# A change to a kernel

A Trainium2 kernel in Tile. Each change is traced through the code before it is run; then its result is given, and at the end why.

## The inputs

From the reference program:

~~~python
D_MODEL = 1024
BATCH = 1
SEQ = 1024
DEPTH = 1
CHUNK = 64
HEAD_DIM = 64
CONV_GROUPS = 8
CONV_DIM = CONV_GROUPS * HEAD_DIM
RWKV_HEADS = 8
RWKV_DIM = RWKV_HEADS * HEAD_DIM
MIX_DIM = CONV_DIM + RWKV_DIM
CONV_K = 3
DECAY_RANK = 64
ICLR_RANK = 64
GATE_RANK = 160
D_FF = 2816
RWKV_COLS = 3 * RWKV_DIM + DECAY_RANK + ICLR_RANK + GATE_RANK
IN_COLS = 3 * CONV_DIM + RWKV_COLS
RMS_EPS = 1e-6
GN_EPS = HEAD_DIM * 1e-5
PLE_DIM = 256
SWA_HEADS = 8
SWA_KV_HEADS = 2
SWA_GROUP = SWA_HEADS // SWA_KV_HEADS
WINDOW = 128
SWA_BLOCK = WINDOW
FOX_HEADS = 8
FOX_BLOCK = 128
D_FF_2 = 4 * D_MODEL
N_BRANCH = 2
SWA_Q = SWA_HEADS * HEAD_DIM
SWA_KV = SWA_KV_HEADS * HEAD_DIM
FOX_W = FOX_HEADS * HEAD_DIM
GATE_W = N_BRANCH * D_MODEL
SPLIT_POINTS = tuple(np.cumsum([SWA_Q, SWA_KV, SWA_KV, FOX_W, FOX_W, FOX_W, FOX_HEADS]).tolist())
D_IN = SPLIT_POINTS[-1] + GATE_W
_drawn_inputs = setup_inputs
def setup_inputs(seed=0):
    out = dict(first_inputs(seed))
    for name, value in second_inputs(seed + 1).items():
        if name != "x":
            out[name + "_2"] = value
    return out
def setup_inputs(seed=0):
    import zlib
    import numpy as np
    out = dict(_drawn_inputs(seed))
    spreads = {}
    factors = {'w2': 3.13,
     'a0': 3.302,
     'k_k': 5.714,
     'k_a': 5.447,
     'lnx_w': 5.952,
     'lnx_b': 8.0,
     'post_mix_g': 3.338,
     'pre_ffn_g': 3.315,
     'ffn_conv_b': 5.706,
     'post_ffn_g': 4.714,
     'g_mix_2': 8.0,
     'swa_sinks_2': 8.0,
     'g_mlp_2': 4.219,
     'g_ple_2': 8.0,
     'g_final_2': 2.878}
    for name, (base, spread) in spreads.items():
        noise = np.random.default_rng([zlib.crc32(name.encode()), seed]).standard_normal(out[name].shape)
        drawn = base * np.exp(spread * noise) if base else spread * noise
        out[name] = __import__('jax').numpy.asarray(drawn.astype(out[name].dtype))
    for name, factor in factors.items():
        out[name] = (out[name] * factor).astype(out[name].dtype)
    return out
~~~

## The kernel

This version passes the check below. Parts that the changes do not touch are left out, as marked.

~~~python
import math
from contextlib import ExitStack
import numpy as np
import concourse.bass as bass
import concourse.tile as tile
from concourse import mybir
from concourse.masks import make_identity
from concourse._compat import with_exitstack
F32 = mybir.dt.float32
F32R = mybir.dt.float32r
AF = mybir.ActivationFunctionType
ALU = mybir.AluOpType
AX = mybir.AxisListType
PSUM = bass.MemoryType.PSUM
D = 1024
NB = 8
H = 512
DC = math.exp(-0.5)
NEG = -1.0e30
CH1 = (5, 5, 4, 4, 4)
CH2 = (5, 5, 5, 5, 4, 4, 4)
BUFS = dict(am=2, q=10, t=49, tg=4, mt=1, pr=1, nm=1, hst=2, xs=2, hw=2, wc=3, cd=2, sm=12, m4=8, edge=16)
PBUFS = dict(mm=4, sp=1, sc=2, sy=1)
class VecMap:
    def __init__(self, table):
        self.n, self.at = 0, {}
        for name, cols in table:
            self.at[name] = self.n
            self.n += cols
VM = VecMap((
# ... lines 31 to 35 left out
class Tiles:
    def __init__(self, pool, bufs):
        self.pool, self.bufs = pool, bufs
    def __call__(self, tag, shape, dt=F32, name=None):
        return self.pool.tile(shape, dt, tag=tag, name=name or tag, bufs=self.bufs[tag])
class Kernel:
    def __init__(self, ctx, tc, vec):
        nc = self.nc = tc.nc
        e = ctx.enter_context
        c = self.const = e(tc.tile_pool(name="const", bufs=1))
        self.wp = e(tc.tile_pool(name="wp", bufs=2))
        self.tiny_pool = e(tc.tile_pool(name="tiny", bufs=2))
        self.a = Tiles(e(tc.tile_pool(name="act", bufs=1)), BUFS)
        self.p = Tiles(e(tc.tile_pool(name="psum", bufs=1, space=PSUM)), PBUFS)
        self.dp = e(tc.tile_pool(name="dram", bufs=1, space=bass.MemoryType.DRAM))
        self.vec = c.tile([128, VM.n], F32, name="vec")
        nc.sync.dma_start(out=self.vec, in_=vec)
        self.ident = c.tile([128, 128], F32, name="ident")
        make_identity(nc, self.ident)
        self.ones = c.tile([128, 128], F32R, name="ones_r")
        nc.vector.tensor_scalar(out=self.ones, in0=self.ident, scalar1=0.0, scalar2=1.0, op0=ALU.mult, op1=ALU.add)
    def t(self, name, dt=F32, tag="t"):
        return self.a(tag, [128, H], dt, name)
    def q(self, name, dt=F32, shape=(128, 1024)):
        return self.a("q", list(shape), dt, name)
    def ps(self, tag, shape=(128, H), name=None):
        return self.p(tag, list(shape), F32, name or "ps_" + tag)
    def pair(self, tag="t", name="pr"):
        if tag == "q":
            x = self.q(name + "q", F32R, (128, 2, H))
            return x[:, 0], x[:, 1]
        return self.t(name + "h", F32R), self.t(name + "l", F32R)
    def dram(self, name, blocks):
        return self.dp.tile([blocks, 128, 1024], F32, name=name)
    def vc(self, name, i):
        c = VM.at[name] + i
        return self.vec[:, c:c + 1]
    def load(self, src, hf, name="ld", tag="t"):
        x = self.t(name, tag=tag)
        self.nc.sync.dma_start(out=x, in_=src[:, hs(hf)])
        return x
    def split(self, src, pair):
        self.nc.scalar.copy(out=pair[0], in_=src)
        self.nc.vector.tensor_tensor(out=pair[1], in0=src, in1=pair[0], op=ALU.subtract)
    def load_w(self, wd, m, kb=8, cols=128):
        nc = self.nc
        raw = self.wp.tile([128, kb, cols], F32, tag="wr", name="wr")
        hi = self.wp.tile([128, kb, cols], F32R, tag="wh", name="wh")
        lo = self.wp.tile([128, kb, cols], F32R, tag="wl", name="wl")
        nc.sync.dma_start(out=raw, in_=wd[m])
        nc.scalar.copy(out=hi, in_=raw)
        nc.vector.tensor_tensor(out=lo, in0=raw, in1=hi, op=ALU.subtract)
        return hi, lo
    def mm3(self, w, x, hf, kb, cols=128, c0=0, n=H):
        ps = self.ps("mm")[:cols, :n]
        for j in range(kb):
            xh, xl = x[j][hf]
            for i, (a, b) in enumerate(((w[0], xh), (w[0], xl), (w[1], xh))):
                self.nc.tensor.matmul(
                    ps, lhsT=a[:, j, :cols], rhs=b[:, c0:c0 + n],
                    start=j == 0 and i == 0, stop=j == kb - 1 and i == 2)
        return ps
    def dense(self, wd, m, x, kb=8, halves=(0, 1), cols=128):
        w = self.load_w(wd, m, kb, cols)
        for hf in halves:
            yield hf, self.mm3(w, x, hf, kb, cols)
    def newton_rsqrt(self, v, q):
        nc = self.nc
        s, y, u = [self.tiny_pool.tile([128, 16], F32, tag=f"tiny{i}", name=f"tiny{i}")[:, :q] for i in range(1, 4)]
        nc.scalar.activation(out=s, in_=v, func=AF.Sqrt)
        nc.vector.reciprocal(y, s)
        nc.vector.tensor_tensor(out=u, in0=y, in1=y, op=ALU.mult)
        nc.vector.tensor_tensor(out=u, in0=u, in1=v, op=ALU.mult)
        nc.vector.tensor_scalar(out=u, in0=u, scalar1=-0.5, scalar2=1.5, op0=ALU.mult, op1=ALU.add)
        nc.vector.tensor_tensor(out=y, in0=y, in1=u, op=ALU.mult)
        return y
    def bcast_rsqrt(self, src, scale, add, op1=ALU.add, tag="t"):
        nc = self.nc
        n = src.shape[-1]
        q = n // 32
        r = self.t("rs", tag=tag)[:, :n]
        nc.vector.transpose(out=r, in_=src)
        v = self.tiny_pool.tile([128, 16], F32, tag="tiny0", name="tiny0")[:, :q]
        nc.vector.tensor_scalar(
            out=v, in0=r.rearrange("p (a b) -> p a b", b=32)[:, :, 0:1].rearrange("p a b -> p (a b)"),
            scalar1=scale, scalar2=add, op0=ALU.mult, op1=op1)
        y = self.newton_rsqrt(v, q)
        nc.vector.transpose(
            out=r.rearrange("p (a b) -> p a b", b=32),
            in_=y.rearrange("p (a b) -> p a b", b=1).to_broadcast([128, q, 32]))
        return r
    def part_sum(self, x, lhs, tag="t", ptag="sp"):
        n = x.shape[-1]
        pr = self.t("smh", F32R, tag)[:, :n], self.t("sml", F32R, tag)[:, :n]
        self.split(x, pr)
        ps = self.ps(ptag)[:, :n]
        self.nc.tensor.matmul(ps, lhsT=lhs, rhs=pr[0], start=True, stop=False)
        self.nc.tensor.matmul(ps, lhsT=lhs, rhs=pr[1], start=False, stop=True)
        return ps
    def rstd(self, srcs):
        nc = self.nc
        n = srcs[0].shape[-1]
        acc = None
        for s in srcs:
            sq = self.t("sq")[:, :n]
            nc.scalar.activation(out=sq, in_=s, func=AF.Square)
            if acc is not None:
                nc.vector.tensor_tensor(out=sq, in0=acc, in1=sq, op=ALU.add)
            acc = sq
        return self.bcast_rsqrt(self.part_sum(acc, self.ones), 1.0 / D, 1e-6)
    def norm_to(self, src, gname):
        nc = self.nc
        r = self.rstd(src)
        out = []
        for j in range(NB):
            x = self.t("xn")
            nc.vector.scalar_tensor_tensor(
                out=x, in0=src[j], scalar=self.vc(gname, j), in1=r, op0=ALU.mult, op1=ALU.mult)
            pr = self.pair(name="x")
            self.split(x, pr)
            out.append(pr)
        return out
    def norm_add(self, src, gname, res_d, hf):
        nc = self.nc
        r = self.rstd(src)
        for j in range(NB):
            x = self.load(res_d[j], hf, "res")
            nc.vector.scalar_tensor_tensor(
                out=src[j], in0=src[j], scalar=self.vc(gname, j), in1=r, op0=ALU.mult, op1=ALU.mult)
            nc.vector.tensor_tensor(out=src[j], in0=src[j], in1=x, op=ALU.add)
    def spill(self, src, dst, hf):
        for j in range(NB):
            self.nc.scalar.dma_start(out=dst[j][:, hs(hf)], in_=src[j])
    def load_pairs(self, srcs, hf, name="y"):
        out = []
        for s in srcs:
            x = self.load(s, hf)
            pr = self.pair(name=name)
            self.split(x, pr)
            out.append(pr)
        return out
def hs(hf):
    return slice(H * hf, H * hf + H)
def halves(x0, x1):
    return [list(p) for p in zip(x0, x1)]
def one(x, hf):
    return [{hf: p} for p in x]
class Mixer:
    def __init__(self, k, a, ya_d, yb_d):
        self.k, self.w, self.ya_d, self.yb_d = k, a, ya_d, yb_d
        nc = k.nc
        c = k.const
        self.d = {n: k.dram("d_" + n, 4) for n in ("sig", "aa", "g", "k", "r", "v")}
        self.d_l = k.dp.tile([8, 2, 16, 32, 32], F32, name="d_l")
        self.d_m = k.dp.tile([8, 2, 16, 8, 4, 32], F32, name="d_m")
        self.d_n = k.dp.tile([8, 4, 32, 32, 8], F32, name="d_n")
        self.hst = {}
        self.omu = c.tile([128, 15], F32, name="omu")
        self.oka = c.tile([128, 4], F32, name="oka")
        for t, n, name in ((self.omu, 15, "shift_mu"), (self.oka, 4, "k_a")):
            v = k.vec[:, VM.at[name]:VM.at[name] + n]
            nc.vector.tensor_scalar(out=t, in0=v, scalar1=-1.0, scalar2=1.0, op0=ALU.mult, op1=ALU.add)
        bo = k.t("bo")[:, 0:128]
        nc.vector.memset(bo, 0.0)
        nc.vector.memset(bo[0:64, 0:64], 1.0)
        nc.vector.memset(bo[64:128, 64:128], 1.0)
        self.bone = c.tile([128, 128], F32R, name="bone")
        nc.vector.tensor_copy(self.bone, bo)
        self.bavg = c.tile([128, 128], F32R, name="bavg")
        nc.vector.tensor_scalar(out=self.bavg, in0=bo, scalar1=1.0 / 64, scalar2=None, op0=ALU.mult)
        self.cmask = c.tile([128, H], F32, name="cmask")
        nc.vector.memset(self.cmask, 1.0)
        nc.vector.memset(self.cmask[:, 0:449:64], 0.0)
        self.amask = c.tile([128, 128], F32, name="amask")
        nc.gpsimd.memset(self.amask, 1.0)
        for p in (0, 64):
            for c0, base in ((0, -1), (64, 0)):
                blk = self.amask[p:p + 64, c0:c0 + 64]
                nc.gpsimd.affine_select(
                    out=blk, in_=blk, pattern=[[1, 64]], compare_op=ALU.is_ge, fill=0.0, base=base,
                    channel_multiplier=-1)
        self.minit = c.tile([128, 8, 32], F32, name="minit")
        nc.vector.memset(self.minit, 0.0)
        for r in range(4):
            nc.vector.memset(
                self.minit[32 * r:32 * r + 32].rearrange("p a b -> p (a b)")[:, r:r + 7 * 36 + 1:36], 1.0)
    def mix(self, blocks, mc, rows=128):
        k = self.k
        nc = k.nc
        prev = None
        mu = k.vc("shift_mu", mc)[:rows]
        for hf, ps in blocks:
            o = k.t("mix")
            nc.scalar.activation(out=o[:rows], in_=ps, func=AF.Copy, scale=self.omu[:rows, mc:mc + 1])
            nc.vector.scalar_tensor_tensor(
                out=o[:rows, 1:], in0=ps[:, :-1], scalar=mu, in1=o[:rows, 1:], op0=ALU.mult, op1=ALU.add)
            if prev is not None:
                nc.vector.scalar_tensor_tensor(
                    out=o[:rows, 0:1], in0=prev, scalar=mu, in1=o[:rows, 0:1], op0=ALU.mult, op1=ALU.add)
            else:
                prev = k.a("m4", [128, 1], name="edge")[:rows]
                nc.scalar.copy(out=prev, in_=ps[:, H - 1:H])
            yield hf, o
    def lora(self, xn):
        k, w = self.k, self.w
        nc = k.nc
        wa, g0, g1 = {}, {}, {}
        for hf, t in self.mix(k.dense(w["w_in1"], 24, xn), 12):
            nc.scalar.activation(out=t[0:64], in_=t[0:64], func=AF.Tanh)
            wa[hf] = t
        for hf, t in self.mix(k.dense(w["w_in1"], 25, xn), 13):
            nc.scalar.activation(out=t, in_=t, func=AF.Sigmoid)
            g0[hf] = t
        for hf, t in self.mix(k.dense(w["w_in1t"], 0, xn, cols=32), 14, rows=32):
            nc.scalar.activation(out=t[:32], in_=t[:32], func=AF.Sigmoid)
            g1[hf] = t
        ws = [k.t(n) for n in ("wa_w", "g2a_w", "g2b_w")]
        nc.sync.dma_start(out=ws[0], in_=w["w2a2"])
        nc.sync.dma_start(out=ws[1], in_=w["g2a"])
        nc.sync.dma_start(out=ws[2][:32], in_=w["g2b"])
        for hf in range(2):
            for j in range(4):
                js = slice(128 * j, 128 * j + 128)
                for kind, name in enumerate(("sig", "aa", "g")):
                    ps = k.ps("sp", name="psl")
                    o = k.t("lo")
                    if kind < 2:
                        r = slice(64 * kind, 64 * kind + 64)
                        nc.tensor.matmul(ps, lhsT=ws[0][r, js], rhs=wa[hf][r], start=True, stop=True)
                        nc.scalar.activation(out=o, in_=ps, func=AF.Sigmoid, bias=k.vc(("w0", "a0")[kind], j))
                    else:
                        nc.tensor.matmul(ps, lhsT=ws[1][:, js], rhs=g0[hf], start=True, stop=False)
                        nc.tensor.matmul(ps, lhsT=ws[2][:32, js], rhs=g1[hf][:32], start=False, stop=True)
                        nc.scalar.copy(out=o, in_=ps)
                    nc.scalar.dma_start(out=self.d[name][j][:, hs(hf)], in_=o)
    def krv(self, j, xn):
        for n, b in (("k", 1), ("r", 0), ("v", 2)):
            for hf, t in self.mix(self.k.dense(self.w["w_in1"], 12 + 4 * b + j, xn), 4 * b + j):
                self.k.nc.scalar.dma_start(out=self.d[n][j][:, hs(hf)], in_=t)
    def conv(self, j, xn):
        k, w = self.k, self.w["w_in1"]
        nc = k.nc
        z, o = k.q("cz"), k.q("co")
        for hf, ps in k.dense(w, j, xn):
            nc.scalar.copy(out=z[:, hs(hf)], in_=ps)
        for hf, ps in k.dense(w, 8 + j, xn):
            nc.vector.tensor_tensor(out=z[:, hs(hf)], in0=z[:, hs(hf)], in1=ps, op=ALU.mult)
        cw = lambda i: k.vc("conv_a_w", 4 * i + j)
        nc.scalar.activation(out=o, in_=z, func=AF.Copy, scale=cw(2))
        nc.vector.scalar_tensor_tensor(
            out=o[:, 1:], in0=z[:, :-1], scalar=cw(1), in1=o[:, 1:], op0=ALU.mult, op1=ALU.add)
        nc.vector.scalar_tensor_tensor(
            out=o[:, 2:], in0=z[:, :-2], scalar=cw(0), in1=o[:, 2:], op0=ALU.mult, op1=ALU.add)
        for hf, ps in k.dense(w, 4 + j, xn):
            nc.vector.tensor_tensor(out=o[:, hs(hf)], in0=o[:, hs(hf)], in1=ps, op=ALU.mult)
        nc.scalar.dma_start(out=self.ya_d[j], in_=o)
    def pre(self, u):
        k = self.k
        nc = k.nc
        j, hf = u
        ui = 2 * j + hf
        d = self.d
        ch = lambda ap: ap.rearrange("p (c t) -> p c t", t=64)
        sig = k.load(d["sig"][j], hf, "sig")
        kt = k.load(d["k"][j], hf, "kt")
        aa = k.load(d["aa"][j], hf, "aa")
        rt = k.load(d["r"][j], hf, "rt")
        vt = k.load(d["v"][j], hf, "vt")
        cum = k.t("cum")
        nc.vector.tensor_tensor_scan(
            out=cum, data0=self.cmask, data1=sig, initial=0.0, op0=ALU.mult, op1=ALU.add)
        W, Wi = k.t("W"), k.t("Wi")
        nc.scalar.activation(out=W, in_=cum, func=AF.Exp, scale=-DC)
        nc.scalar.activation(out=Wi, in_=cum, func=AF.Exp, scale=DC)
        wc = k.a("wc", [128, 8])
        nc.scalar.copy(out=wc, in_=W[:, 63:512:64])
        sq = k.t("sq")
        nc.scalar.activation(out=sq, in_=kt, func=AF.Square, scale=k.vc("k_k", j))
        rn = k.bcast_rsqrt(k.part_sum(sq, self.bone), 1.0, 1e-24, op1=ALU.max)
        kk = k.t("kk")
        nc.vector.scalar_tensor_tensor(out=kk, in0=kt, scalar=k.vc("k_k", j), in1=rn, op0=ALU.mult, op1=ALU.mult)
        ar = k.q("ar", shape=(128, 8, 2, 64))
        bk = k.q("bk", shape=(128, 8, 2, 64))
# ... lines 319 to 325 left out
        nc.scalar.activation(out=aa, in_=aa, func=AF.Identity, scale=k.vc("k_a", j), bias=self.oka[:, j:j + 1])
        nc.vector.tensor_tensor(out=aa, in0=aa, in1=kt, op=ALU.mult)
        nc.vector.tensor_tensor(out=bk[:, :, 1, :], in0=ch(aa), in1=ch(Wi), op=ALU.mult)
        am = k.a("am", [128, 8, 2, 128], name="am")
        for g in range(2):
            for p in range(2):
                q = slice(64 * p, 64 * p + 64)
                ps = k.ps("sp", (128, 4, 128), "psA")
# ... lines 334 to 344 left out
        lt = k.q("lt", shape=(128, 32, 32))
        for r in range(4):
            nc.sync.dma_start(out=lt[32 * r:32 * r + 32], in_=d_l.rearrange("b u i t -> (b u) i t"))
        nc.vector.scalar_tensor_tensor(
            out=aa, in0=rt, scalar=k.vc("r_k", j), in1=aa, op0=ALU.mult, op1=ALU.mult)
        bv = k.t("bv")
        nc.vector.tensor_tensor(out=bv, in0=k.part_sum(aa, self.bone), in1=vt, op=ALU.mult)
        bt = k.q("bt", shape=(128, 8, 128))
        uv = k.q("uv", shape=(128, 8, 128))
        nc.gpsimd.memset(uv[0:64], 0.0)
        for g in range(2):
            ps = k.ps("sp", (128, 4, 128), "psB")
# ... lines 357 to 359 left out
        ps = k.ps("sp", (128, 4, 128), "psV")
# ... lines 361 to 365 left out
        mt = k.a("mt", [128, 8, 32])
        nc.vector.tensor_copy(mt, self.minit)
        pr = k.a("pr", [128, 8, 32])
# ... lines 369 to 376 left out
        nm = k.a("nm", [128, 32, 8])
# ... lines 378 to 383 left out
    def chain(self, u, st):
        k = self.k
        nc = k.nc
        j, hf = u
        ar, am, bt, uv, wcs, bv, d_n = st
        amu = am.rearrange("p c h t -> p (c h) t")
        tr = k.a("t", [64, 16, 4, 8], name="tr")
        for r in range(4):
            nc.sync.dma_start(out=tr[0:32, :, r], in_=d_n[r, 0:16].rearrange("u t s -> t u s"))
        ps = k.ps("sc", (128, 16, 32), "psR")
# ... lines 394 to 397 left out
        nc.scalar.copy(out=tr[32:64].rearrange("p u r s -> p u (r s)"), in_=ps[32:64])
        ps = k.ps("sc", (128, 16, 32), "psT")
# ... lines 400 to 403 left out
        nc.scalar.copy(out=amu[0:32, :, 32:64], in_=ps[0:32])
        hst = k.a("hst", [128, 9, 64])
        if hf:
            nc.sync.dma_start(out=hst[:, 0], in_=self.hst[j])
        psy = k.ps("sy", (128, 8, 64), "psy")
        for c in range(8):
            first = hf == 0 and c == 0
            ps = k.ps("sc", (128, 64), "psX")
# ... lines 412 to 420 left out
            ps = k.ps("sc", (128, 128), "psU")
# ... lines 422 to 425 left out
            ps = k.ps("sc", (128, 64), "psH")
# ... lines 427 to 442 left out
        if not hf:
            self.hst[j] = k.dp.tile([128, 64], F32, name="d_h")
            nc.sync.dma_start(out=self.hst[j], in_=hst[:, 8])
        return psy, bv
    def post(self, u, psy, bv):
        k = self.k
        nc = k.nc
        j, hf = u
        y = k.t("y", tag="tg")
        nc.scalar.copy(out=y, in_=psy.rearrange("p c t -> p (c t)"))
        mean = k.part_sum(y, self.bavg, tag="tg", ptag="sy")
        nc.vector.tensor_tensor(out=y, in0=y, in1=mean, op=ALU.subtract)
        sq = k.t("ysq", tag="tg")
        nc.scalar.activation(out=sq, in_=y, func=AF.Square)
        rs = k.bcast_rsqrt(k.part_sum(sq, self.bavg, tag="tg", ptag="sy"), 1.0, 64e-5, tag="tg")
        nc.vector.scalar_tensor_tensor(out=y, in0=y, scalar=k.vc("lnx_w", j), in1=rs, op0=ALU.mult, op1=ALU.mult)
        nc.vector.scalar_tensor_tensor(out=y, in0=y, scalar=k.vc("lnx_b", j), in1=bv, op0=ALU.add, op1=ALU.add)
        gg = k.load(self.d["g"][j], hf, "gg", tag="tg")
        nc.vector.tensor_tensor(out=y, in0=y, in1=gg, op=ALU.mult)
        nc.scalar.dma_start(out=self.yb_d[j][:, hs(hf)], in_=y)
class GatedUp:
    def __init__(self, k, w, nff):
        self.k, self.w, self.nff = k, w, nff
        self.edge = {}
    def __call__(self, j, x, hvs):
# ... lines 468 to 470 left out
        for part in (0, 1):
            m = part * nff + j
            c = lambda i: k.vc("ffn_conv_w", i * 2 * nff + m)
            for hf, ps in k.dense(self.w, m, x, halves=hvs):
# ... lines 475 to 491 left out
                    ts[hf] = t
                else:
                    nc.vector.tensor_tensor(out=t, in0=ts[hf], in1=t, op=ALU.mult)
                    out[hf] = k.pair("tq"[1 - hf], "h")
                    k.split(t, out[hf])
        return out
class SquaredUp:
    def __init__(self, k, w):
        self.k, self.w = k, w
    def __call__(self, j, x, hvs):
        k = self.k
        out = {}
        for hf, ps in k.dense(self.w, j, x, halves=hvs):
            t = k.t("ft", tag="tg")
            k.nc.scalar.activation(out=t, in_=ps, func=AF.Relu)
            k.nc.vector.tensor_tensor(out=t, in0=t, in1=t, op=ALU.mult)
            out[hf] = k.pair("tq"[1 - hf], "h")
            k.split(t, out[hf])
        return out
class Ffn:
    def __init__(self, k, up, w_dn, chunks, seed=None):
        self.k, self.up, self.w_dn, self.chunks = k, up, w_dn, chunks
        self.acc = None
        self.seed = seed
        self.first = {}
    def begin(self, x, hf, js):
        for j in js:
            self.first.setdefault(j, {}).update(self.up(j, x, (hf,)))
    def alloc(self):
        k = self.k
        acc = []
# ... lines 523 to 532 left out
        self.acc = acc
    def down(self, ci, hid, hvs, fresh):
        k = self.k
        for m in range(NB):
            for hf, ps in k.dense(self.w_dn[ci], m, hid, kb=len(hid), halves=hvs):
                o = self.acc[m][:, hs(hf)]
                if fresh:
                    k.nc.scalar.copy(out=o, in_=ps)
                else:
                    k.nc.vector.tensor_tensor(out=o, in0=o, in1=ps, op=ALU.add)
# ... lines 543 to 558 left out
class Attention:
    def __init__(self, k, a, xn, sw_d, fx_d, gt_d):
        self.k, self.w, self.xn = k, a, xn
        self.sw_d, self.fx_d, self.gt_d = sw_d, fx_d, gt_d
        self.d_c = k.dp.tile([8, 1024], F32, name="d_c")
        nc = k.nc
        self.sinks = k.const.tile([128, 8], F32, name="sinks")
        nc.sync.dma_start(out=self.sinks, in_=a["sinks"][0:1, :].to_broadcast([128, 8]))
        self.cmsk = k.const.tile([128, 128], F32, name="cmsk")
        nc.gpsimd.memset(self.cmsk, 0.0)
        nc.gpsimd.affine_select(
            out=self.cmsk, in_=self.cmsk, pattern=[[-1, 128]], compare_op=ALU.is_ge, fill=NEG, base=0,
            channel_multiplier=1)
    def gate(self, m, hvs):
        k = self.k
        for hf, ps in k.dense(self.w["w_in2g"], m, self.xn, halves=hvs):
            g = k.t("gt")
            k.nc.scalar.activation(out=g, in_=ps, func=AF.Tanh, scale=0.5)
            k.nc.scalar.dma_start(out=self.gt_d[m][:, hs(hf)], in_=g)
# ... lines 578 to 581 left out
        for hf, ps in k.dense(self.w["w_in2f"], 0, self.xn, cols=8):
# ... lines 583 to 600 left out
        for hf, ps in k.dense(self.w["w_in2"], m, self.xn):
            v = k.t("v")
            nc.scalar.copy(out=v, in_=ps)
            pt = k.ps("sp", (128, 4, 128), "psv")
# ... lines 605 to 608 left out
    def queries(self, m):
        k = self.k
        nc = k.nc
        s = k.a("am", [128, 2, 1024], F32R, "qs")
        for hf, ps in k.dense(self.w["w_in2"], m, self.xn):
            for e in range(2):
                own, other = slice(64 * e, 64 * e + 64), slice(64 - 64 * e, 128 - 64 * e)
                nc.scalar.activation(out=s[own, e, hs(hf)], in_=ps[own], func=AF.Copy, scale=0.125)
                nc.vector.scalar_tensor_tensor(
                    out=s[other, e, hs(hf)], in0=ps[own], scalar=0.125, in1=s[own, e, hs(hf)],
                    op0=ALU.mult, op1=ALU.subtract)
        return s
# ... lines 621 to 625 left out
        for hf, ps in k.dense(self.w["w_in2"], m, self.xn):
# ... lines 627 to 634 left out
    def small(self, n=1):
        return self.k.a("sm", [128, n], name="sm")
# ... lines 637 to 651 left out
    def swa_block(self, kv, i, qs, kh, kl, v, bias):
        k = self.k
        nc = k.nc
        lo = max(0, i - 1) * 128
        n = (i + 1) * 128 - lo
        m, nm, sm, es = [self.small(4) for _ in range(4)]
        sc = k.q("S", shape=(128, 4, 256))
        for b in range(2):
            ps = k.ps("sc", (128, 2, 256), "pss")
# ... lines 661 to 680 left out
        return sc, lo, n
    def swa_pv(self, kv, i, v, sc, lo, n):
        k = self.k
        nc = k.nc
        po = k.ps("sy", (128, 2, 256), "pso")[0:64]
        nkb = n // 128
        for b in range(nkb):
            pt = k.ps("sp", (128, 4, 128), "pst")
# ... lines 689 to 700 left out
        nc.scalar.copy(out=y, in_=po)
# ... lines 702 to 705 left out
    def fox_bias(self, j):
        cs = []
        for e in range(2):
            c = self.k.q("cb")
            self.k.nc.sync.dma_start(out=c, in_=self.d_c[2 * j + e:2 * j + e + 1, :].to_broadcast([128, 1024]))
            cs.append(c)
        return cs
    def fox_scores(self, st, g):
        k = self.k
        nc = k.nc
        qs, kh, kl, cs = st
        out = {}
        for i in (2 * g, 2 * g + 1):
            rest = k.t("S2") if 4 <= i < 6 else None
            for e in range(2):
                own = slice(64 * e, 64 * e + 64)
                qc = slice(128 * i, 128 * i + 128)
# ... lines 723 to 726 left out
                for c0 in range(0, 128 * i + 128, H):
                    n = min(H, 128 * i + 128 - c0)
                    kc = slice(c0, c0 + n)
                    s = rest[:, 256 * e:256 * e + n] if c0 and rest is not None else k.t("S")[:, :n]
                    ps = k.ps("sc", name="pss")[:, :n]
                    nc.tensor.matmul(ps, lhsT=qs[:, e, qc], rhs=kh[e][:, kc], start=True, stop=False)
                    nc.tensor.matmul(ps, lhsT=qs[own, e, qc], rhs=kl[0][own, kc], start=False, stop=True)
# ... lines 734 to 756 left out
        return out
    def fox_pv(self, j, v, g, sc):
        k = self.k
        nc = k.nc
        po = k.ps("sy", (128, 2, 256), "pso")[0:64]
# ... lines 762 to 766 left out
                pt = k.ps("sp", (128, 4, 128), "pst")
# ... lines 768 to 781 left out
        nc.scalar.copy(out=y, in_=po)
# ... lines 783 to 786 left out
        def filler(n=1):
            for _ in range(n):
                if gates:
                    self.gate(*gates.pop(0))
# ... lines 791 to 826 left out
def branches(k, a, sw_d, fx_d, gt_d, res_d, h_d, hf):
# ... lines 828 to 839 left out
        pr = k.pair("q", "mx")
# ... lines 841 to 843 left out
        mixed.append(pr)
    src = []
    for m in range(NB):
        r = k.load(res_d[m], hf, "res")
        for _, ps in k.dense(a["w_mo"], m, one(mixed, hf), halves=(hf,)):
            nc.vector.tensor_tensor(out=r, in0=ps, in1=r, op=ALU.add)
        src.append(r)
    k.spill(src, h_d, hf)
    return src
def ple_proj(k, a, pj_d):
    p = halves(*[k.load_pairs([a["p"][0], a["p"][1]], hf, "p") for hf in range(2)])
    for m in range(NB):
        for hf, ps in k.dense(a["w_pp"], m, p, kb=2):
            o = k.t("pj")
            k.nc.scalar.copy(out=o, in_=ps)
            k.nc.scalar.dma_start(out=pj_d[m][:, hs(hf)], in_=o)
def ple(k, a, xn, hf, acc, pj_d, out, pieces):
    nc = k.nc
    for c0, n in pieces:
# ... lines 863 to 872 left out
        src = [acc[m][:, ts] for m in range(NB)]
# ... lines 874 to 880 left out
def tile_blocks(ctx, tc, a, out):
    k = Kernel(ctx, tc, a["vec"])
    nc = k.nc
    d = k.dram
    ya_d, yb_d, h_d, h2_d, h3_d = d("ya_d", 4), d("yb_d", 4), d("h_d", 8), d("h2_d", 8), d("h3_d", 8)
    sw_d, fx_d, gt_d, pj_d = d("sw_d", 4), d("fx_d", 4), d("gt_d", 16), d("pj_d", 8)
    norm_x = lambda hf: k.norm_to([k.load(a["x"][j], hf, "x") for j in range(NB)], "pre_mix_g")
    x0 = norm_x(0)
    ple_proj(k, a, pj_d)
    x1 = norm_x(1)
    xn = halves(x0, x1)
    mixer = Mixer(k, a, ya_d, yb_d)
    ff1 = Ffn(k, GatedUp(k, a["w_up"], 22), a["w_dn"], CH1)
    ff_in = [{} for _ in range(NB)]
    def w_out(hf):
        y = one(k.load_pairs([ya_d[j] for j in range(4)] + [yb_d[j] for j in range(4)], hf), hf)
        src = []
        for m in range(NB):
            for _, ps in k.dense(a["w_out"], m, y, halves=(hf,)):
                t = k.t("mx")
                nc.scalar.copy(out=t, in_=ps)
                src.append(t)
        return src
    def w_out_norm(src, hf):
        k.norm_add(src, "post_mix_g", a["x"], hf)
        k.spill(src, h_d, hf)
        for j, p in enumerate(k.norm_to(src, "pre_ffn_g")):
            ff_in[j][hf] = p
    hold = {}
    def w_out0():
        hold["src"] = w_out(0)
    steps = {
        1: [lambda: mixer.krv(2, xn)],
        2: [lambda: mixer.krv(3, xn)],
        3: [lambda: mixer.conv(0, xn)],
        4: [lambda: mixer.conv(1, xn)],
        5: [lambda: mixer.conv(2, xn), lambda: mixer.conv(3, xn)],
        6: [w_out0],
        7: [lambda: w_out_norm(hold["src"], 0), lambda: ff1.begin(ff_in, 0, range(0, 2))],
        8: [lambda: ff1.begin(ff_in, 0, range(2, CH1[0]))],
    }
    mixer.lora(xn)
    mixer.krv(0, xn)
    units = [(j, hf) for hf in range(2) for j in range(4)]
    st = mixer.pre(units[0])
    mixer.krv(1, xn)
    for i in range(1, 9):
        nxt = mixer.pre(units[i]) if i < 8 else None
        psy, bv = mixer.chain(units[i - 1], st)
        mixer.post(units[i - 1], psy, bv)
        st = nxt
        for f in steps[i]:
            f()
    w_out_norm(w_out(1), 1)
    ff1.begin(ff_in, 1, range(CH1[0]))
    at_in = [{} for _ in range(NB)]
    def finish1(hf, src):
        k.norm_add(src, "post_ffn_g", h_d, hf)
        k.spill(src, h2_d, hf)
        for j, p in enumerate(k.norm_to(src, "g_mix_2")):
            at_in[j][hf] = p
# ... lines 942 to 944 left out
    ff_in = [{} for _ in range(NB)]
    for hf in range(2):
        src = branches(k, a, sw_d, fx_d, gt_d, h2_d, h3_d, hf)
        for j, p in enumerate(k.norm_to(src, "g_mlp_2")):
            ff_in[j][hf] = p
    for hf in range(2):
        ff2.begin(ff_in, hf, range(CH2[0]))
    pl_in = [{} for _ in range(NB)]
    def finish2(hf, src):
        for j, p in enumerate(k.norm_to(src, "g_ple_2")):
            pl_in[j][hf] = p
    ff2.run(ff_in, finish2)
    ple(k, a, pl_in, 0, ff2.acc, pj_d, out, ((0, 512),))
    ple(k, a, pl_in, 1, ff2.acc, pj_d, out, ((0, 256), (256, 256)))
def _blocks(w, cols=128):
    kk, m = w.shape
    return np.ascontiguousarray(w.reshape(kk // 128, 128, m // cols, cols).transpose(2, 1, 0, 3))
def _feature_major(x):
    return np.ascontiguousarray(x.T).reshape(-1, 128, x.shape[0])
def _chunks(w, sizes):
    out, j = [], 0
    for n in sizes:
        out.append(_blocks(w[128 * j:128 * (j + n)]))
        j += n
    return out
def _vectors(inputs):
    v = np.zeros((128, VM.n), np.float32)
    for name, c in VM.at.items():
        x = np.asarray(inputs[name]).reshape(-1)
        n = -(-x.size // 128)
        b = np.zeros(n * 128, x.dtype)
        b[:x.size] = x
        v[:, c:c + n] = b.reshape(n, 128).T
    return v
# ... lines 979 to 1004 left out
def kernel(**inputs):
# ... lines 1006 to 1009 left out
    def dram(name, x):
        if isinstance(x, list):
            return [dram(f"{name}_{n}", y) for n, y in enumerate(x)]
        arrays[f"in_{name}"] = x
        return nc.dram_tensor(f"in_{name}", x.shape, mybir.dt.from_np(x.dtype), kind="ExternalInput").ap()
    a = {n: dram(n, x) for n, x in lay_out(inputs).items()}
    out = nc.dram_tensor("out_0", (8, 128, 1024), F32, kind="ExternalOutput").ap()
# ... lines 1017 to 1021 left out
~~~

## The check

Each version is built for the chip and then run in the instruction-level simulator with its race detector on. The run must end, and the outputs must be finite and agree with the reference within bounds. A version can fail by a data race, a semaphore race, a deadlock, NaN or inf, wrong values, a read of memory that it has not written, or a refusal by the build. The simulator fills memory that was never written with NaN and refuses most reads of bytes that still belong to an earlier tile. Tile gives a tile its slot at its first write; tiles of one tag take their slots in the order in which the code first writes them, while other ready work may be reordered; a deadlock over slots is found when the kernel is built.

## Change 1, to the kernel above

~~~diff
--- before.py
+++ after.py
@@ -19,8 +19,8 @@
 NEG = -1.0e30
 CH1 = (5, 5, 4, 4, 4)
 CH2 = (5, 5, 5, 5, 4, 4, 4)
-BUFS = dict(am=2, q=10, t=49, tg=4, mt=1, pr=1, nm=1, hst=2, xs=2, hw=2, wc=3, cd=2, sm=12, m4=8, edge=16)
-PBUFS = dict(mm=4, sp=1, sc=2, sy=1)
+BUFS = dict(am=2, q=10, t=35, tp=14, tg=4, tr=1, mt=1, pr=1, nm=1, hst=2, xs=2, hw=2, wc=4, cd=2, sm=10, m4=4, edge=12)
+PBUFS = dict(mm=3, sp=2, sc=2, sy=1)
 class VecMap:
     def __init__(self, table):
         self.n, self.at = 0, {}
@@ -64,7 +64,7 @@
         if tag == "q":
             x = self.q(name + "q", F32R, (128, 2, H))
             return x[:, 0], x[:, 1]
-        return self.t(name + "h", F32R), self.t(name + "l", F32R)
+        return self.t(name + "h", F32R, tag), self.t(name + "l", F32R, tag)
     def dram(self, name, blocks):
         return self.dp.tile([blocks, 128, 1024], F32, name=name)
     def vc(self, name, i):
@@ -99,9 +99,9 @@
         w = self.load_w(wd, m, kb, cols)
         for hf in halves:
             yield hf, self.mm3(w, x, hf, kb, cols)
-    def newton_rsqrt(self, v, q):
+    def newton_rsqrt(self, v, q, th):
         nc = self.nc
-        s, y, u = [self.tiny_pool.tile([128, 16], F32, tag=f"tiny{i}", name=f"tiny{i}")[:, :q] for i in range(1, 4)]
+        s, y, u = [self.tiny_pool.tile([128, 16], F32, tag=f"{th}{i}", name=f"tiny{i}")[:, :q] for i in range(1, 4)]
         nc.scalar.activation(out=s, in_=v, func=AF.Sqrt)
         nc.vector.reciprocal(y, s)
         nc.vector.tensor_tensor(out=u, in0=y, in1=y, op=ALU.mult)
@@ -115,11 +115,11 @@
         q = n // 32
         r = self.t("rs", tag=tag)[:, :n]
         nc.vector.transpose(out=r, in_=src)
-        v = self.tiny_pool.tile([128, 16], F32, tag="tiny0", name="tiny0")[:, :q]
+        v = self.tiny_pool.tile([128, 16], F32, tag=tag + "0", name="tiny0")[:, :q]
         nc.vector.tensor_scalar(
             out=v, in0=r.rearrange("p (a b) -> p a b", b=32)[:, :, 0:1].rearrange("p a b -> p (a b)"),
             scalar1=scale, scalar2=add, op0=ALU.mult, op1=op1)
-        y = self.newton_rsqrt(v, q)
+        y = self.newton_rsqrt(v, q, tag)
         nc.vector.transpose(
             out=r.rearrange("p (a b) -> p a b", b=32),
             in_=y.rearrange("p (a b) -> p a b", b=1).to_broadcast([128, q, 32]))
@@ -142,7 +142,7 @@
             if acc is not None:
                 nc.vector.tensor_tensor(out=sq, in0=acc, in1=sq, op=ALU.add)
             acc = sq
-        return self.bcast_rsqrt(self.part_sum(acc, self.ones), 1.0 / D, 1e-6)
+        return self.bcast_rsqrt(self.part_sum(acc, self.ones, ptag="mm"), 1.0 / D, 1e-6)
     def norm_to(self, src, gname):
         nc = self.nc
         r = self.rstd(src)
@@ -166,11 +166,11 @@
     def spill(self, src, dst, hf):
         for j in range(NB):
             self.nc.scalar.dma_start(out=dst[j][:, hs(hf)], in_=src[j])
-    def load_pairs(self, srcs, hf, name="y"):
+    def load_pairs(self, srcs, hf, name="y", tag="t"):
         out = []
         for s in srcs:
             x = self.load(s, hf)
-            pr = self.pair(name=name)
+            pr = self.pair(tag, name)
             self.split(x, pr)
             out.append(pr)
         return out
@@ -219,13 +219,13 @@
         for r in range(4):
             nc.vector.memset(
                 self.minit[32 * r:32 * r + 32].rearrange("p a b -> p (a b)")[:, r:r + 7 * 36 + 1:36], 1.0)
-    def mix(self, blocks, mc, rows=128):
+    def mix(self, blocks, mc, rows=128, tag="t"):
         k = self.k
         nc = k.nc
         prev = None
         mu = k.vc("shift_mu", mc)[:rows]
         for hf, ps in blocks:
-            o = k.t("mix")
+            o = k.t("mix", tag=tag)
             nc.scalar.activation(out=o[:rows], in_=ps, func=AF.Copy, scale=self.omu[:rows, mc:mc + 1])
             nc.vector.scalar_tensor_tensor(
                 out=o[:rows, 1:], in0=ps[:, :-1], scalar=mu, in1=o[:rows, 1:], op0=ALU.mult, op1=ALU.add)
@@ -236,38 +236,42 @@
                 prev = k.a("m4", [128, 1], name="edge")[:rows]
                 nc.scalar.copy(out=prev, in_=ps[:, H - 1:H])
             yield hf, o
-    def lora(self, xn):
-        k, w = self.k, self.w
-        nc = k.nc
-        wa, g0, g1 = {}, {}, {}
-        for hf, t in self.mix(k.dense(w["w_in1"], 24, xn), 12):
-            nc.scalar.activation(out=t[0:64], in_=t[0:64], func=AF.Tanh)
-            wa[hf] = t
-        for hf, t in self.mix(k.dense(w["w_in1"], 25, xn), 13):
-            nc.scalar.activation(out=t, in_=t, func=AF.Sigmoid)
-            g0[hf] = t
-        for hf, t in self.mix(k.dense(w["w_in1t"], 0, xn, cols=32), 14, rows=32):
-            nc.scalar.activation(out=t[:32], in_=t[:32], func=AF.Sigmoid)
-            g1[hf] = t
-        ws = [k.t(n) for n in ("wa_w", "g2a_w", "g2b_w")]
-        nc.sync.dma_start(out=ws[0], in_=w["w2a2"])
-        nc.sync.dma_start(out=ws[1], in_=w["g2a"])
-        nc.sync.dma_start(out=ws[2][:32], in_=w["g2b"])
-        for hf in range(2):
+    def low_rank(self, j, hf, name, terms, func, bias=None):
+        k = self.k
+        nc = k.nc
+        ps = k.ps("sp", name="psl")
+        for i, (w, x) in enumerate(terms):
+            nc.tensor.matmul(ps, lhsT=w[:, 128 * j:128 * j + 128], rhs=x, start=i == 0, stop=i == len(terms) - 1)
+        o = k.t("lo")
+        if bias is not None:
+            nc.scalar.activation(out=o, in_=ps, func=func, bias=k.vc(bias, j))
+        else:
+            nc.scalar.copy(out=o, in_=ps)
+        nc.scalar.dma_start(out=self.d[name][j][:, hs(hf)], in_=o)
+    def decay_rate(self, xn):
+        k = self.k
+        nc = k.nc
+        w = k.t("wa_w", tag="tp")
+        nc.sync.dma_start(out=w, in_=self.w["w2a2"])
+        for hf, x in self.mix(k.dense(self.w["w_in1"], 24, xn), 12):
+            nc.scalar.activation(out=x[0:64], in_=x[0:64], func=AF.Tanh)
             for j in range(4):
-                js = slice(128 * j, 128 * j + 128)
-                for kind, name in enumerate(("sig", "aa", "g")):
-                    ps = k.ps("sp", name="psl")
-                    o = k.t("lo")
-                    if kind < 2:
-                        r = slice(64 * kind, 64 * kind + 64)
-                        nc.tensor.matmul(ps, lhsT=ws[0][r, js], rhs=wa[hf][r], start=True, stop=True)
-                        nc.scalar.activation(out=o, in_=ps, func=AF.Sigmoid, bias=k.vc(("w0", "a0")[kind], j))
-                    else:
-                        nc.tensor.matmul(ps, lhsT=ws[1][:, js], rhs=g0[hf], start=True, stop=False)
-                        nc.tensor.matmul(ps, lhsT=ws[2][:32, js], rhs=g1[hf][:32], start=False, stop=True)
-                        nc.scalar.copy(out=o, in_=ps)
-                    nc.scalar.dma_start(out=self.d[name][j][:, hs(hf)], in_=o)
+                self.low_rank(j, hf, "sig", [(w[0:64], x[0:64])], AF.Sigmoid, "w0")
+                self.low_rank(j, hf, "aa", [(w[64:128], x[64:128])], AF.Sigmoid, "a0")
+    def gate(self, xn):
+        k = self.k
+        nc = k.nc
+        w = [k.t(n, tag="tg") for n in ("g2a_w", "g2b_w")]
+        nc.sync.dma_start(out=w[0], in_=self.w["g2a"])
+        nc.sync.dma_start(out=w[1][:32], in_=self.w["g2b"])
+        g0 = {}
+        for hf, x in self.mix(k.dense(self.w["w_in1"], 25, xn), 13, tag="tg"):
+            nc.scalar.activation(out=x, in_=x, func=AF.Sigmoid)
+            g0[hf] = x
+        for hf, x in self.mix(k.dense(self.w["w_in1t"], 0, xn, cols=32), 14, rows=32):
+            nc.scalar.activation(out=x[:32], in_=x[:32], func=AF.Sigmoid)
+            for j in range(4):
+                self.low_rank(j, hf, "g", [(w[0], g0[hf]), (w[1][:32], x[:32])], None)
     def krv(self, j, xn):
         for n, b in (("k", 1), ("r", 0), ("v", 2)):
             for hf, t in self.mix(self.k.dense(self.w["w_in1"], 12 + 4 * b + j, xn), 4 * b + j):
@@ -275,44 +279,46 @@
     def conv(self, j, xn):
         k, w = self.k, self.w["w_in1"]
         nc = k.nc
-        z, o = k.q("cz"), k.q("co")
+        z, o = [k.t("cz") for _ in range(2)], [k.t("co") for _ in range(2)]
+        cw = lambda i: k.vc("conv_a_w", 4 * i + j)
         for hf, ps in k.dense(w, j, xn):
-            nc.scalar.copy(out=z[:, hs(hf)], in_=ps)
+            nc.scalar.copy(out=z[hf], in_=ps)
         for hf, ps in k.dense(w, 8 + j, xn):
-            nc.vector.tensor_tensor(out=z[:, hs(hf)], in0=z[:, hs(hf)], in1=ps, op=ALU.mult)
-        cw = lambda i: k.vc("conv_a_w", 4 * i + j)
-        nc.scalar.activation(out=o, in_=z, func=AF.Copy, scale=cw(2))
-        nc.vector.scalar_tensor_tensor(
-            out=o[:, 1:], in0=z[:, :-1], scalar=cw(1), in1=o[:, 1:], op0=ALU.mult, op1=ALU.add)
-        nc.vector.scalar_tensor_tensor(
-            out=o[:, 2:], in0=z[:, :-2], scalar=cw(0), in1=o[:, 2:], op0=ALU.mult, op1=ALU.add)
+            nc.vector.tensor_tensor(out=z[hf], in0=z[hf], in1=ps, op=ALU.mult)
+            nc.scalar.activation(out=o[hf], in_=z[hf], func=AF.Copy, scale=cw(2))
+            for i in (1, 2):
+                nc.vector.scalar_tensor_tensor(
+                    out=o[hf][:, i:], in0=z[hf][:, :-i], scalar=cw(2 - i), in1=o[hf][:, i:], op0=ALU.mult, op1=ALU.add)
+                if hf:
+                    nc.vector.scalar_tensor_tensor(
+                        out=o[1][:, :i], in0=z[0][:, H - i:], scalar=cw(2 - i), in1=o[1][:, :i],
+                        op0=ALU.mult, op1=ALU.add)
         for hf, ps in k.dense(w, 4 + j, xn):
-            nc.vector.tensor_tensor(out=o[:, hs(hf)], in0=o[:, hs(hf)], in1=ps, op=ALU.mult)
-        nc.scalar.dma_start(out=self.ya_d[j], in_=o)
+            nc.vector.tensor_tensor(out=o[hf], in0=o[hf], in1=ps, op=ALU.mult)
+            nc.scalar.dma_start(out=self.ya_d[j][:, hs(hf)], in_=o[hf])
     def pre(self, u):
         k = self.k
         nc = k.nc
         j, hf = u
-        ui = 2 * j + hf
         d = self.d
         ch = lambda ap: ap.rearrange("p (c t) -> p c t", t=64)
-        sig = k.load(d["sig"][j], hf, "sig")
-        kt = k.load(d["k"][j], hf, "kt")
-        aa = k.load(d["aa"][j], hf, "aa")
-        rt = k.load(d["r"][j], hf, "rt")
-        vt = k.load(d["v"][j], hf, "vt")
-        cum = k.t("cum")
+        sig = k.load(d["sig"][j], hf, "sig", "tp")
+        kt = k.load(d["k"][j], hf, "kt", "tp")
+        aa = k.load(d["aa"][j], hf, "aa", "tp")
+        rt = k.load(d["r"][j], hf, "rt", "tp")
+        vt = k.load(d["v"][j], hf, "vt", "tp")
+        cum = k.t("cum", tag="tp")
         nc.vector.tensor_tensor_scan(
             out=cum, data0=self.cmask, data1=sig, initial=0.0, op0=ALU.mult, op1=ALU.add)
-        W, Wi = k.t("W"), k.t("Wi")
+        W, Wi = k.t("W", tag="tp"), k.t("Wi", tag="tp")
         nc.scalar.activation(out=W, in_=cum, func=AF.Exp, scale=-DC)
         nc.scalar.activation(out=Wi, in_=cum, func=AF.Exp, scale=DC)
         wc = k.a("wc", [128, 8])
         nc.scalar.copy(out=wc, in_=W[:, 63:512:64])
-        sq = k.t("sq")
+        sq = k.t("sq", tag="tp")
         nc.scalar.activation(out=sq, in_=kt, func=AF.Square, scale=k.vc("k_k", j))
-        rn = k.bcast_rsqrt(k.part_sum(sq, self.bone), 1.0, 1e-24, op1=ALU.max)
-        kk = k.t("kk")
+        rn = k.bcast_rsqrt(k.part_sum(sq, self.bone, tag="tp"), 1.0, 1e-24, op1=ALU.max, tag="tp")
+        kk = k.t("kk", tag="tp")
         nc.vector.scalar_tensor_tensor(out=kk, in0=kt, scalar=k.vc("k_k", j), in1=rn, op0=ALU.mult, op1=ALU.mult)
         ar = k.q("ar", shape=(128, 8, 2, 64))
         bk = k.q("bk", shape=(128, 8, 2, 64))
@@ -326,6 +332,16 @@
         nc.scalar.activation(out=aa, in_=aa, func=AF.Identity, scale=k.vc("k_a", j), bias=self.oka[:, j:j + 1])
         nc.vector.tensor_tensor(out=aa, in0=aa, in1=kt, op=ALU.mult)
         nc.vector.tensor_tensor(out=bk[:, :, 1, :], in0=ch(aa), in1=ch(Wi), op=ALU.mult)
+        nc.vector.scalar_tensor_tensor(
+            out=aa, in0=rt, scalar=k.vc("r_k", j), in1=aa, op0=ALU.mult, op1=ALU.mult)
+        bv = k.t("bv", tag="tp")
+        nc.vector.tensor_tensor(out=bv, in0=k.part_sum(aa, self.bone, tag="tp"), in1=vt, op=ALU.mult)
+        return u, ar, bk, vt, wc, bv
+    def solve(self, st):
+        k = self.k
+        nc = k.nc
+        (j, hf), ar, bk, vt, wc, bv = st
+        ui = 2 * j + hf
         am = k.a("am", [128, 8, 2, 128], name="am")
         for g in range(2):
             for p in range(2):
@@ -345,10 +361,6 @@
         lt = k.q("lt", shape=(128, 32, 32))
         for r in range(4):
             nc.sync.dma_start(out=lt[32 * r:32 * r + 32], in_=d_l.rearrange("b u i t -> (b u) i t"))
-        nc.vector.scalar_tensor_tensor(
-            out=aa, in0=rt, scalar=k.vc("r_k", j), in1=aa, op0=ALU.mult, op1=ALU.mult)
-        bv = k.t("bv")
-        nc.vector.tensor_tensor(out=bv, in0=k.part_sum(aa, self.bone), in1=vt, op=ALU.mult)
         bt = k.q("bt", shape=(128, 8, 128))
         uv = k.q("uv", shape=(128, 8, 128))
         nc.gpsimd.memset(uv[0:64], 0.0)
@@ -387,7 +399,7 @@
         j, hf = u
         ar, am, bt, uv, wcs, bv, d_n = st
         amu = am.rearrange("p c h t -> p (c h) t")
-        tr = k.a("t", [64, 16, 4, 8], name="tr")
+        tr = k.a("tr", [64, 16, 4, 8])
         for r in range(4):
             nc.sync.dma_start(out=tr[0:32, :, r], in_=d_n[r, 0:16].rearrange("u t s -> t u s"))
         ps = k.ps("sc", (128, 16, 32), "psR")
@@ -492,7 +504,7 @@
                     ts[hf] = t
                 else:
                     nc.vector.tensor_tensor(out=t, in0=ts[hf], in1=t, op=ALU.mult)
-                    out[hf] = k.pair("tq"[1 - hf], "h")
+                    out[hf] = k.pair(("q", "tp")[hf], "h")
                     k.split(t, out[hf])
         return out
 class SquaredUp:
@@ -505,7 +517,7 @@
             t = k.t("ft", tag="tg")
             k.nc.scalar.activation(out=t, in_=ps, func=AF.Relu)
             k.nc.vector.tensor_tensor(out=t, in0=t, in1=t, op=ALU.mult)
-            out[hf] = k.pair("tq"[1 - hf], "h")
+            out[hf] = k.pair(("q", "tp")[hf], "h")
             k.split(t, out[hf])
         return out
 class Ffn:
@@ -716,7 +728,7 @@
         qs, kh, kl, cs = st
         out = {}
         for i in (2 * g, 2 * g + 1):
-            rest = k.t("S2") if 4 <= i < 6 else None
+            rest = k.t("S2", tag="tp") if 4 <= i < 6 else None
             for e in range(2):
                 own = slice(64 * e, 64 * e + 64)
                 qc = slice(128 * i, 128 * i + 128)
@@ -727,7 +739,7 @@
                 for c0 in range(0, 128 * i + 128, H):
                     n = min(H, 128 * i + 128 - c0)
                     kc = slice(c0, c0 + n)
-                    s = rest[:, 256 * e:256 * e + n] if c0 and rest is not None else k.t("S")[:, :n]
+                    s = rest[:, 256 * e:256 * e + n] if c0 and rest is not None else k.t("S", tag="tp")[:, :n]
                     ps = k.ps("sc", name="pss")[:, :n]
                     nc.tensor.matmul(ps, lhsT=qs[:, e, qc], rhs=kh[e][:, kc], start=True, stop=False)
                     nc.tensor.matmul(ps, lhsT=qs[own, e, qc], rhs=kl[0][own, kc], start=False, stop=True)
@@ -844,14 +856,14 @@
         mixed.append(pr)
     src = []
     for m in range(NB):
-        r = k.load(res_d[m], hf, "res")
+        r = k.load(res_d[m], hf, "res", "tp")
         for _, ps in k.dense(a["w_mo"], m, one(mixed, hf), halves=(hf,)):
             nc.vector.tensor_tensor(out=r, in0=ps, in1=r, op=ALU.add)
         src.append(r)
     k.spill(src, h_d, hf)
     return src
 def ple_proj(k, a, pj_d):
-    p = halves(*[k.load_pairs([a["p"][0], a["p"][1]], hf, "p") for hf in range(2)])
+    p = halves(*[k.load_pairs([a["p"][0], a["p"][1]], hf, "p", "q") for hf in range(2)])
     for m in range(NB):
         for hf, ps in k.dense(a["w_pp"], m, p, kb=2):
             o = k.t("pj")
@@ -884,7 +896,7 @@
     d = k.dram
     ya_d, yb_d, h_d, h2_d, h3_d = d("ya_d", 4), d("yb_d", 4), d("h_d", 8), d("h2_d", 8), d("h3_d", 8)
     sw_d, fx_d, gt_d, pj_d = d("sw_d", 4), d("fx_d", 4), d("gt_d", 16), d("pj_d", 8)
-    norm_x = lambda hf: k.norm_to([k.load(a["x"][j], hf, "x") for j in range(NB)], "pre_mix_g")
+    norm_x = lambda hf: k.norm_to([k.load(a["x"][j], hf, "x", "tp") for j in range(NB)], "pre_mix_g")
     x0 = norm_x(0)
     ple_proj(k, a, pj_d)
     x1 = norm_x(1)
@@ -897,7 +909,7 @@
         src = []
         for m in range(NB):
             for _, ps in k.dense(a["w_out"], m, y, halves=(hf,)):
-                t = k.t("mx")
+                t = k.t("mx", tag=("t", "tp")[hf])
                 nc.scalar.copy(out=t, in_=ps)
                 src.append(t)
         return src
@@ -909,27 +921,33 @@
     hold = {}
     def w_out0():
         hold["src"] = w_out(0)
-    steps = {
-        1: [lambda: mixer.krv(2, xn)],
-        2: [lambda: mixer.krv(3, xn)],
-        3: [lambda: mixer.conv(0, xn)],
-        4: [lambda: mixer.conv(1, xn)],
-        5: [lambda: mixer.conv(2, xn), lambda: mixer.conv(3, xn)],
-        6: [w_out0],
-        7: [lambda: w_out_norm(hold["src"], 0), lambda: ff1.begin(ff_in, 0, range(0, 2))],
-        8: [lambda: ff1.begin(ff_in, 0, range(2, CH1[0]))],
+    fill = {
+        0: [lambda: mixer.krv(3, xn)],
+        1: [lambda: mixer.conv(0, xn)],
+        2: [lambda: mixer.conv(1, xn)],
+        3: [lambda: mixer.conv(2, xn)],
+        4: [lambda: mixer.conv(3, xn)],
+        5: [w_out0],
+        6: [lambda: w_out_norm(hold["src"], 0), lambda: ff1.begin(ff_in, 0, range(0, 2))],
+        7: [lambda: ff1.begin(ff_in, 0, range(2, CH1[0]))],
     }
-    mixer.lora(xn)
+    units = [(j, hf) for hf in range(2) for j in range(4)]
     mixer.krv(0, xn)
-    units = [(j, hf) for hf in range(2) for j in range(4)]
-    st = mixer.pre(units[0])
+    mixer.decay_rate(xn)
+    pre = mixer.pre(units[0])
     mixer.krv(1, xn)
-    for i in range(1, 9):
-        nxt = mixer.pre(units[i]) if i < 8 else None
-        psy, bv = mixer.chain(units[i - 1], st)
-        mixer.post(units[i - 1], psy, bv)
-        st = nxt
-        for f in steps[i]:
+    st = mixer.solve(pre)
+    pre = mixer.pre(units[1])
+    mixer.krv(2, xn)
+    mixer.gate(xn)
+    for i in range(8):
+        psy, bv = mixer.chain(units[i], st)
+        if i < 7:
+            st = mixer.solve(pre)
+        mixer.post(units[i], psy, bv)
+        if i < 6:
+            pre = mixer.pre(units[i + 2])
+        for f in fill[i]:
             f()
     w_out_norm(w_out(1), 1)
     ff1.begin(ff_in, 1, range(CH1[0]))
~~~

### Trace

1. The diff in order.
- Constants: `t` 49→35, new `tp=14`, new `tr=1`, `wc` 4, `sm` 10, `m4` 4, `edge` 12; PSUM `mm` 3, `sp` 2.
- `pair`: passes its tag on.
- `newton_rsqrt` and `bcast_rsqrt`: tiny tags carry the caller's tag.
- `rstd`: sums in bank tag `mm`.
- `load_pairs` and `mix`: take a tag.
- `lora`: becomes `low_rank`, `decay_rate`, `gate`.
- `conv`: half tiles in `t` instead of two `q` tiles.
- `pre`: moves to `tp` and is cut into `pre` and `solve`.
- `chain`: own tag `tr`.
- FFN pairs for half 1, fox scores, `branches` residuals, x loads and `w_out(1)`: to `tp`.
- `ple_proj` pairs: to `q`.
- Main loop: reordered.

2. PSUM: 3+2+2+1 = 8 banks, each tile at most 512 fp32. The `rstd` sum writes columns of an `mm` tile and a transpose reads them. It fits.

3. SBUF: 35+14 = 49 tiles of 2048 B, as before. `tr` adds 16·4·8·4 = 2048 B. Tiny tags go from 4 to at most 12, two 64 B slots each: +1024 B. `wc` adds 32 B, and `sm`, `m4` and `edge` shrink. Growth is under 3.1 KiB. The shapes of `xs`, `hw`, `cd` and `VM.n` are left out, so the total cannot be formed.

4. Tag `t` at the start. `x0` takes 16 tiles. While `x1` is built, at j=7 there are 16 + 14 + `rs` + `xn` = 32, then the pair makes 34 of 35. Afterwards 32 stay live for `xn`, leaving 3. The eight x loads sit in `tp` (8 of 14). `ple_proj` holds four `q` tiles of 10.

5. `decay_rate`: does it need more than 3 free `t`? `x` for a half is one tile, and each `lo` leaves by DMA. Half 1's `mix` waits for a `lo` or for the first `x`, which waits for nothing later. Operands: `w[0:64]` with `x[0:64]`, `w[64:128]` with `x[64:128]`, the same start partitions on both sides. Tanh touches only `x[0:64]`, and `prev` was copied from PSUM before the yield, so the shift edge is unaffected.

6. `gate`: `tg` holds `g2a_w`, `g2b_w`, `g0[0]`, `g0[1]`, exactly 4. The 32-row `x` is in `t`. Terms run start=True, False, then stop on the second; `func` None reaches only the copy branch. All four `tg` tiles free when `gate` ends. In `post`, y, ysq, smh, sml make 4, and `rs` follows once the matmuls have released the pair. No cycle.

7. `conv` with 3 free slots and four tiles. z[0], z[1], o[0] take all three when o[1] wants its first write. Can z[0] go? No: the edge op for o[1] reads `z[0][:, H - i:]`. Can o[0] go? It needs the third dense, half 0, then its multiply and DMA. That work needs a weight slot (both earlier sets end with their matmuls) and an `mm` bank (freed once the z multiply read it), and no `t` tile after o[1]. It is ready while o[1] waits, and ready work may be moved ahead. o[0] then frees and o[1] proceeds. This is tight, but not a cycle.

8. `conv` values. i=1: `o[hf][:,1:]` adds z[:511]·cw(1), and for half 1 column 0 adds z[0] column 511. i=2: cw(0) with columns 510 and 511 going to 0 and 1. This equals the 1024-wide version; z[0] has its multiply before any of these reads. `ya_d` is written in both halves.

9. `tp` in `pre`. Held from outside: the pending `bv`, possibly one older until `post`, and possibly the earlier unit's `vt` until `solve`. Names: sig, kt, aa, rt, vt, cum (6), W, Wi, sq, smh, sml, rs, kk. sig ends at the scan and cum at the two Exps; at kk about 8 are live. Even 3 outside plus 8 is under 14. The second `part_sum` comes after more releases. Older holders wait only for `solve`, `chain` and `post` of an earlier unit.

10. Split `pre`/`solve`: vt, bk, ar, wc, bv are passed; `ui` is recomputed as 2j+hf. The bonus term now rewrites `aa` after `bk[:, :, 1, :]` was produced, so bk is right. Several lines of `solve` are left out, so whether they use `ch` or `W` is not judged.

11. `q` in the loop: chain i holds ar, bt, uv; the next unit holds ar, bk, then lt, bt, uv: 8 of 10. After `solve`, 3 + 2 for `pre(i+2)`. At fill 6 the last state (3) plus two FFN pairs is 5; at fill 7 there are five pairs. `am` has two users, `wc` three in 4 slots.

12. Data order, trips 0, 1, 5, 7. `pre(units[2])` at i=0 follows `krv(2)`; `pre(units[3])` at i=1 follows `krv(3)` in fill 0. `gate` writes `d["g"]` before `post(0)`. At i=5 `w_out0` reads yb half 0 (posts 0 to 3) and ya (conv 3 in fill 4). At i=7 no `solve` runs, and `st` from i=6 was used. For half 1 `self.hst[j]` was stored by unit j. Tile orders these tracked accesses.

13. `solve(i+1)` precedes `post(i)` while psy holds the one `sy` bank. psy's release is a copy needing only chain i, so even a `sy` user inside `solve` would wait without a cycle.

14. `w_out(1)`: 16 ff_in + 16 y tiles + one load = at most 33 of 35; the eight `mx` go in `tp` and end with `norm_to`. Then `begin` for half 1 takes 5·2 = 10 `tp`. In later chunks 10 + 8 exceed 14, but the later pairs wait for the earlier `down`, which needs no later pair. Edges: 5·2 = 10 crossing halves, if one per part; capacity 12. The allocation is left out.

15. Fox: g=2 makes 2·(1+2) = 6, g=3 makes 2·4 = 8; both groups in flight make 14, exactly the capacity. The look-ahead loop is left out. In `branches` the eight residuals end at `norm_to`. The other attention users of `t`, now with 3 free, are partly left out.

16. Forecast: no printed line shows a fault. The riskiest new access is the first write of o[1] in `conv`, closed by `nc.scalar.dma_start(out=self.ya_d[j][:, hs(hf)], in_=o[hf])` for half 0, which depends on nothing behind o[1]. The remaining risk is a slot deadlock in the unseen attention or FFN lines; a pass is expected.

Verdict before the run: it passes the check (chance of passing: 77 in 100).

### Result

The version passed the check.

## Why change 1 passed

A near version deadlocked:

~~~text
DeadlockException: Deadlock detected!
Tile hl_7577 (needed by I-7579, InstTensorTensor from kernel.py::79) is waiting for a slot of tag 't' of pool 'act' (bufs=35); all of that tag's slots are held by hh_7496, hh_7576, hl_7497, xh_6232, xh_6238, xh_6244, xh_6250, xh_6256, xh_6262, xh_6268, xh_6274, xh_7374, xh_7380, xh_7386, xh_7392, xh_7398, xh_7404, xh_7410, xh_7416, xl_6233, xl_6239, xl_6245, xl_6251, xl_6257, xl_6263, xl_6269, xl_6275, xl_7375, xl_7381, xl_7387, xl_7393, xl_7399, xl_7405, xl_7411, xl_7417.
[cut]
~~~

From that version to this one:

~~~diff
--- before.py
+++ after.py
@@ -65,5 +65,5 @@
             x = self.q(name + "q", F32R, (128, 2, H))
             return x[:, 0], x[:, 1]
-        return self.t(name + "h", F32R), self.t(name + "l", F32R)
+        return self.t(name + "h", F32R, tag), self.t(name + "l", F32R, tag)
     def dram(self, name, blocks):
         return self.dp.tile([blocks, 128, 1024], F32, name=name)
~~~

The easiest place to break is tag `t`, cut from 49 slots to 35. Both halves of `ff_in` keep 8 pairs each in it, 32 tiles, so 3 remain.

`ff1.begin(ff_in, 1, range(CH1[0]))` then makes five hidden pairs, 10 tiles, which stay live until `down`. The call asks for `("q", "tp")[hf]`, but only `return self.t(name + "h", F32R, tag), self.t(name + "l", F32R, tag)` sends them to `tp`, with 14 slots.

The near version accepted the tag and dropped it, so the pairs fell back to `t`. Its message lists exactly that: 16 `xh`, 16 `xl`, and `hh_7496`, `hl_7497`, `hh_7576`, together 35. `hl_7577`, the low half of the second pair, found no slot at the subtract of `split`. Likely this is the half-1 call of `ff1`, since the message does not name the call. The `x` pairs are still needed by the remaining up-projections, and the first hidden pair by a `down` that is written later, so nothing could leave.

The code gives the counts. The rule is in the message: a tile waits while all slots of its tag are held. Before the change the half-1 pairs were asked for in `t` itself, which was harmless, because 32 + 10 = 42 fits in 49.

On a chip. No chip run of this version is shown, and a pass in the simulator leaves that open.

The trace in hindsight. The forecast was right. Step 14 decided it: "`begin` for half 1 takes 5·2 = 10 `tp`", which holds only through the `pair` edit that step 1 lists as "passes its tag on". The trace never set 32 + 10 against 35 for the case without it.

Step 14 is incomplete in "In later chunks 10 + 8 exceed 14": `CH1` is `(5, 5, 4, 4, 4)`, so 10 + 8 is right for the second and third chunks, but the first two give 10 + 10 = 20. The waiting argument covers both.

The pass settles that four `conv` tiles get through 3 free slots in step 7, and that the build accepts the space left open in step 3. Steps 10, 14 and 15 leaned partly on left-out lines. The pass shows no slot deadlock there.

To carry over. When a pool tag is split and its slot count lowered, follow the tag argument through each helper to the allocation, and add the tiles that would fall back to the default tag against its new count.
